# A change to a kernel

A Trainium2 kernel in raw Bass. Each change is traced through the code before it is run; then its result is given, and at the end why.

## The inputs

From the reference program:

~~~python
D_MODEL = 1024
BATCH = 1
SEQ = 256
DEPTH = 2
DEC_BATCH = 8
DEC_SEQ = 1
PAST_LEN = 1024
PAGE_SIZE = 128
GM_GROUPS = 4
GM_GROUP_DIM = D_MODEL // 16
W_A = GM_GROUPS * GM_GROUP_DIM
GM_CHUNK = 128
MLA_HEADS = 4
MLA_NOPE = 64
MLA_ROPE = 32
MLA_V = 64
MLA_Q_RANK = D_MODEL // 4
MLA_KV_RANK = D_MODEL // 8
W_B = MLA_HEADS * MLA_V
MLA_SCALE = (MLA_NOPE + MLA_ROPE) ** -0.5
ROPE_THETA = 10000.0
Q_BLOCK = 128
GDN_HEADS = 4
GDN_DK = 64
GDN_DV = 64
W_C = GDN_HEADS * GDN_DV
QKV_DIM = GDN_HEADS * (2 * GDN_DK + GDN_DV)
CONV_W = 4
GDN_CHUNK = 64
MEM_TOKENS = 256
MEM_HEADS = 4
MEM_DIM = 64
W_M = MEM_HEADS * MEM_DIM
N_BRANCH = 4
BR_WIDTH = 256
N_GROUPS = 4
EXPERTS_PER_GROUP = 8
N_EXPERTS = N_GROUPS * EXPERTS_PER_GROUP
TOP_K = 2
D_EXPERT = D_MODEL // 4
EPS = 1e-6
IN_SPLITS = (2 * W_A, MLA_Q_RANK, MLA_KV_RANK, MLA_ROPE, QKV_DIM, W_C, GDN_HEADS, GDN_HEADS, W_M, N_BRANCH * D_MODEL)
IN_DIM = sum(IN_SPLITS)
~~~

The reference program's inputs, by name, type and shape:

~~~text
x_prompt: float32 [1, 256, 1024]
mem_prompt: float32 [1, 256, 1024]
x_sample: float32 [8, 1, 1024]
cache_mla_ckv: float32 [2, 80, 128, 128]
cache_mla_kr: float32 [2, 80, 128, 32]
cache_mem_k: float32 [2, 8, 256, 4, 64]
cache_mem_v: float32 [2, 8, 256, 4, 64]
state_gdn: float32 [2, 8, 4, 64, 64]
state_conv: float32 [2, 8, 3, 768]
page_table: int32 [8, 8]
norm1_g: float32 [2, 1024]
w_in: float32 [2, 1024, 6312]
gm_norm_g: float32 [2, 256]
gm_ws: float32 [2, 4, 128, 128]
gm_b: float32 [2, 4, 128]
mla_cq_g: float32 [2, 256]
mla_w_uq: float32 [2, 256, 4, 96]
mla_qn_g: float32 [2, 64]
mla_qr_g: float32 [2, 32]
mla_ckv_g: float32 [2, 128]
mla_kr_g: float32 [2, 32]
mla_w_uk: float32 [2, 128, 4, 64]
mla_kn_g: float32 [2, 64]
mla_w_uv: float32 [2, 128, 4, 64]
gdn_conv_w: float32 [2, 4, 768]
gdn_a_log: float32 [2, 4]
gdn_dt_bias: float32 [2, 4]
gdn_out_g: float32 [2, 64]
mem_norm_g: float32 [2, 1024]
mem_w_kv: float32 [2, 1024, 512]
mem_qn_g: float32 [2, 64]
mem_kn_g: float32 [2, 64]
w_branch: float32 [2, 4, 256, 1024]
w_out: float32 [2, 1024, 1024]
norm2_g: float32 [2, 1024]
moe_wg: float32 [2, 1024, 4]
moe_bg: float32 [2, 4]
moe_we: float32 [2, 1024, 32]
moe_be: float32 [2, 32]
moe_w_gate: float32 [2, 32, 1024, 256]
moe_w_up: float32 [2, 32, 1024, 256]
moe_w_down: float32 [2, 32, 256, 1024]
~~~

## The kernel

This version passes the check below. Parts that the changes do not touch are left out, as marked.

~~~python
from contextlib import ExitStack
import numpy as np
import concourse.bass as bass
from concourse import mybir
F32 = mybir.dt.float32
F32R = mybir.dt.float32r
I32 = mybir.dt.int32
U32 = mybir.dt.uint32
ALU = mybir.AluOpType
ACT = mybir.ActivationFunctionType
AX = mybir.AxisListType
P = 128
D_MODEL = 1024
KT = D_MODEL // P
DEPTH = 2
NP_TOK = 256
NS_TOK = 8
T = NP_TOK + NS_TOK
CHUNKS = ((0, P), (P, P), (NP_TOK, NS_TOK))
# ... lines 20 to 22 left out
QK = HD + ROPE
# ... lines 24 to 28 left out
MEM = 256
# ... lines 30 to 57 left out
RANK_OF = {quad: r for r, quad in enumerate(ORDER)}
# ... lines 59 to 70 left out
GROUP_OF = {v: g for g, members in enumerate(GROUPS) for v in members}
# ... lines 72 to 74 left out
def plan():
    home, loads, last, uses = {}, [], {}, {}
    seen = {"base": 0, "spill": 0}
    for at, (v, j) in enumerate(PIECES):
# ... lines 79 to 93 left out
TM_V, TM_CKV, TM_KR, TM_BETA, TM_ALPHA, TM_W = 0, 256, 384, 416, 420, 424
FM_U, FM_CQ, FM_QKV, FM_ZG, FM_MQ, FM_N = 0, 2, 4, 10, 12, 14
# ... lines 96 to 106 left out
VEC_COLS = dict(g1=8, cq_g=2, conv=24, gdn_g=1, mq_g=1, memn_g=8, g2=8, ws0=2, b0=2, kn_g=1)
# ... lines 108 to 111 left out
VEC_W = _at
# ... lines 113 to 132 left out
    half = ROPE // 2
# ... lines 134 to 163 left out
def build(nc, A):
    with ExitStack() as top:
# ... lines 166 to 172 left out
        xT = alloc(top, "xT", [P, KT, T])
        hT = alloc(top, "hT", [P, KT, T])
        tm = alloc(top, "tm", [P, 3, TM_W])
        cst = alloc(top, "cst", [P, EXPERT_W])
        branch_cst = alloc(top, "branch_cst", [P, CONST_W - EXPERT_W])
        ones = alloc(top, "ones", [P, P])
        epsc = alloc(top, "epsc", [P, 1])
        idf = alloc(top, "idf", [P, NS_TOK])
        vec = alloc(top, "vec", [P, VEC_W])
        row = alloc(top, "row", [P, ROW_W])
        bank = [top.enter_context(nc.psum_tensor(f"bank{i}", [P, 512], F32)) for i in range(8)]
# ... lines 184 to 191 left out
        def V(name, i=0, n=1):
            return vec[:, VEC_AT[name] + i:VEC_AT[name] + i + n]
# ... lines 194 to 200 left out
            def sb(self, name, shape, dt=F32):
                return alloc(self.ctx, f"{self.name}_{name}", shape, dt)
# ... lines 203 to 218 left out
            def step(ins, name=default, wait=True):
                count[name] = count.get(name, 0) + 1
                ins.then_inc(ph.sem(name), 1)
                if wait:
                    eng.wait_ge(ph.sem(name), count[name])
# ... lines 224 to 235 left out
    pe.matmul(out, wh, xh, start=start, stop=False)
    pe.matmul(out, wh, xl, start=False, stop=False)
    return pe.matmul(out, wl, xh, start=False, stop=stop)
def project(nc, A, E, l, F):
    xT, hT, zT, tm, brT, ones, bank, C, V, R = (
        E[k] for k in ("xT", "hT", "zT", "tm", "brT", "ones", "bank", "C", "V", "R"))
    MIX_AT = 4
    with E["Phase"]("proj") as ph:
        S = ph.sem
        sq = ph.sb("sq", [P, KT, T])
        rstd = ph.sb("rstd", [P, T])
        wtm = ph.sb("wtm", [P, KT, TM_W])
        wfm = [ph.sb(f"wfm{i}", [P, KT, P]) for i in range(2)]
# ... lines 249 to 254 stand in the diff
        ws = ph.sb("ws", [P, H, P])
        bias = ph.sb("bias", [P, 2, P])
        mixed = ph.sb("mixed", [P, 2, T])
        few = ph.sb("few", [P, TM_W])
        pages = ph.sb("pages", [P, NS_TOK], I32)
        half = KT // 2
        @ph.b.sync
        def _(sp):
            if l == 0:
# ... lines 264 to 271 stand in the diff
            sp.dma_start(ws[:], A["gm_ws"][l]).then_inc(S("ws_loaded"), 16)
            sp.dma_start(E["branch_cst"][:], A["cst"][:, EXPERT_W:]).then_inc(S("cst_loaded"), 16)
            if l == 0:
                sp.dma_start(E["cst"][:], A["cst"][:, 0:EXPERT_W]).then_inc(S("cst_loaded"), 16)
                sp.dma_start(pages[:], A["pages"]).then_inc(S("cst_loaded"), 16)
            for g in range(2):
                sp.dma_start(bias[HD * g:HD * g + HD], A["gm_b"][l, g].partition_broadcast(HD))\
                    .then_inc(S("bias_loaded"), 16)
            with sp.Fori(1, FM_N // 2) as t:
                for i in range(2):
                    tile = A["w_fm"][l, 2 * t + i]
                    sp.wait_ge(S(f"w{i}_split"), t)
                    sp.dma_start(wfm[i][:], tile).then_inc(S(f"wfm{i}_loaded"), 16)
            for i in range(2):
                gate_load(sp, S, A, l, F, i, i)
            for i in range(2):
                sp.wait_ge(S(f"gw{i}_loaded"), 16)
            sp.wait_ge(S("cst_loaded"), 16 if l else 48)
            sp.wait_ge(S("v_ready"), 2)
            sp.dma_start(A["o_gv"][l], gv[0:NS_TOK, 2, :]).then_inc(S("v_stored"), 16)
            sp.wait_ge(S("v_stored"), 16)
        @ph.b.vector
        def _(dve):
            step = E["stepper"](ph, dve, "dve_step")
            tt = nc.vector.tensor_tensor
            if l == 0:
# ... lines 298 to 315 stand in the diff
                high_part(nc, hsp[0][:, ks], hT[:, ks]).then_inc(S("h_high"), 1)
            for i in range(2):
# ... lines 318 to 338 stand in the diff
            split(2)
            dve.wait_ge(S("vroot_ready"), 1)
            step(nc.vector.reciprocal(ss[:], ss[:]))
            step(tt(gv[:], gv[:], ss[:].unsqueeze(2).to_broadcast([P, 3, 256]), ALU.mult), "v_ready")
# ... lines 343 to 349 stand in the diff
                dve.wait_ge(S("mix_done"), c + 1)
                step(tt(mixed[:, :, c * P:c * P + P], bank[6 + c][:, 0:256].rearrange("p (a i) -> p a i", a=2),
                        bias[:], ALU.add))
            dve.wait_ge(S("vT_done"), 1)
            for a in range(2):
                step(nc.vector.tensor_scalar(mixed[:, a, NP_TOK:T], bank[0][:, NS_TOK * a:NS_TOK * a + NS_TOK],
# ... lines 356 to 371 stand in the diff
                    if c == 0:
                        pe.wait_ge(S("h_ready"), k + 1)
                    mm = pe.matmul(bank[1 + c][:, 0:TM_W], hT[:, k, P * c:P * c + P], wtm[:, k, :],
                                   start=k == 0, stop=k == KT - 1)
                mm.then_inc(S("tm_done"), 1)
            for k in range(KT):
                g = k % 4
                mm = pe.matmul(bank[3][32 * g:32 * g + 32, 0:TM_W], hT[:, k, T - 32:T], wtm[:, k, :],
                               start=k < 4, stop=k >= 4)
            mm.then_inc(S("tm_done"), 1)
            def tile(i):
                for k in range(KT):
                    mm = multiply_split(pe, bank[4 + i][:, 0:T], [w[:, k, :] for w in wsp[i]],
                                        [h[:, k, :] for h in hsp], start=k == 0, stop=k == KT - 1)
                mm.then_inc(S(f"fm{i}_done"), 1)
            def pair(t):
                for i in range(2):
# ... lines 389 to 394 stand in the diff
                tile(i)
# ... lines 396 to 401 stand in the diff
                pair(t)
            pe.wait_ge(S("v_ready"), 2)
            pe.wait_ge(S("ws_ready"), 1)
            for c in range(2):
                for g in range(H):
                    o = HD * (g % 2)
                    mm = pe.matmul(bank[6 + c][o:o + HD, P * (g // 2):P * (g // 2) + P],
                                   gv[:, c, HD * g:HD * g + HD], ws[:, g, :], start=True, stop=True)
                mm.then_inc(S("mix_done"), 1)
            for a in range(2):
                mm = pe.transpose(bank[0][:, NS_TOK * a:NS_TOK * a + NS_TOK], gv[0:NS_TOK, 2, P * a:P * a + P],
                                  C("ident")[0:NS_TOK, 0:NS_TOK])
            mm.then_inc(S("vT_done"), 1)
            with pe.Fori(MIX_AT, FM_N // 2) as t:
# ... lines 416 to 451 stand in the diff
    if used is not None:
        sp.wait_ge(S("gate_done"), used)
    sp.dma_start(F["wf"][slot][:], src).then_inc(S(f"gw{slot}_loaded"), 16)
def gate_multiply(pe, S, E, F, slot, loads, to, copied=None):
    if not isinstance(loads, int) or loads:
        pe.wait_ge(S(f"gw{slot}_loaded"), 16 * loads)
    if copied is not None:
        pe.wait_ge(S("gate_copied"), copied)
    for k in range(KT):
        mm = pe.matmul(E["bank"][to][:, 0:T], F["wf"][slot][:, k, :], E["hT"][:, k, :], start=k == 0,
                       stop=k == KT - 1)
    mm.then_inc(S("gate_done"), 1)
def gate_copy(nc, act, S, E, F, r, of):
    act.wait_ge(S("gate_done"), r + 1)
    at = F["at"] + r
    dst = F["gT"][:, at, :] if isinstance(at, int) else F["gT"][:, bass.ds(at, 1), :].squeeze(1)
    nc.scalar.copy(dst, E["bank"][of][:, 0:T]).then_inc(S("gate_copied"), 1)
def memory(nc, A, E, l, F):
    zT, brT, bank, C, V, R, ones = (E[k] for k in ("zT", "brT", "bank", "C", "V", "R", "ones"))
    with E["Phase"]("mem") as ph:
        S = ph.sem
        memT = F["memT"]
        sq = ph.sb("sq", [P, KT, MEM])
        rstd = ph.sb("rstd", [P, MEM])
# ... lines 476 to 489 left out
        pT = sq[:].rearrange("p k m -> p (k m)").rearrange("p (s h t) -> p s h t", s=2, h=H)
# ... lines 491 to 513 left out
        def _(pe):
# ... lines 515 to 517 left out
            for k in range(KT):
                mm = pe.matmul(bank[0][:, 0:MEM], ones[:], sq[:, k, :], start=k == 0, stop=k == KT - 1)
# ... lines 520 to 597 left out
        def _(act):
# ... lines 599 to 603 left out
            nc.scalar.activation(rstd[:], bank[0][:, 0:MEM], ACT.Sqrt, bias=E["epsc"][:], scale=1.0 / D_MODEL)\
                .then_inc(S("root_ready"), 1)
            act.wait_ge(S("qss_done"), 1)
            for t in range(2):
                nc.scalar.activation(qsq[:, t, :], bank[1 + t][:, 0:T], ACT.Sqrt, bias=E["epsc"][:],
                                     scale=1.0 / HD).then_inc(S("qroot_ready"), 1)
            gates(2, 3, 4, 5)
            act.wait_ge(S("kss_ready"), 1)
            nc.scalar.activation(kss[:], kss[:], ACT.Sqrt, bias=E["epsc"][:], scale=1.0 / HD)\
                .then_inc(S("kroot_ready"), 1)
            act.wait_ge(S("shift_s"), 1)
            nc.scalar.activation(scs[:], scs[:], ACT.Exp, scale=MEM_SCALE).then_inc(S("exps_done"), 1)
            act.wait_ge(S("sc_copied"), 4)
            nc.scalar.activation(sc[:], sc[:], ACT.Exp, scale=MEM_SCALE).then_inc(S("exp_done"), 1)
            gates(6, 7)
            for i in range(4):
                c, half = i // 2, i % 2
                act.wait_ge(S("pT_done"), i + 1)
                nc.scalar.copy(pT[:, half, :, P * c:P * c + P], bank[i][:].rearrange("p (h t) -> p h t", h=H))\
                    .then_inc(S("pT_copied"), 1)
        @ph.b.vector
        def _(dve):
            step = E["stepper"](ph, dve, "dve_step")
            step(nc.vector.tensor_tensor(sq[:], memT[:], memT[:], ALU.mult), "memsq_ready", wait=False)
            mq = zT[:, FM_MQ:FM_MQ + 2, :]
            step(nc.vector.tensor_tensor(qsq[:], mq, mq, ALU.mult), "qsq_ready")
            dve.wait_ge(S("root_ready"), 1)
            step(nc.vector.reciprocal(rstd[:], rstd[:]))
            for k in range(KT):
                step(nc.vector.scalar_tensor_tensor(memT[:, k, :], memT[:, k, :], V("memn_g", k), rstd[:],
                                                    ALU.mult, ALU.mult), "memh_ready", wait=False)
            dve.wait_ge(S("qroot_ready"), 2)
            step(nc.vector.reciprocal(qsq[:], qsq[:]), "q_ready")
            step(nc.vector.tensor_tensor(qT[:], mq, qsq[:], ALU.mult), "q_ready")
            step(nc.vector.tensor_scalar(qT[:], qT[:], V("mq_g"), None, ALU.mult), "q_ready")
# ... lines 639 to 651 left out
            step(nc.vector.reciprocal(kss[:], kss[:]))
# ... lines 653 to 667 left out
            step(nc.vector.reciprocal(sms[:], sms[:]))
# ... lines 669 to 680 left out
            step(nc.vector.reciprocal(sm[:], sm[:]))
# ... lines 682 to 705 left out
        sb = lambda name, shape, dt=F32: E["alloc"](both, f"mla_{name}", shape, dt)
# ... lines 707 to 718 left out
def rotate(step, nc, x, cos, sin, tmp, name="dve_step"):
    half = ROPE // 2
    x1, x2 = x[..., 0:half], x[..., half:ROPE]
    for i, (a, b) in enumerate(((x1, cos), (x2, sin), (x1, sin), (x2, cos))):
# ... lines 723 to 725 left out
def mla_prompt(nc, A, E, l, B, F):
    zT, tm, bank, C, V, R, ones = (E[k] for k in ("zT", "tm", "bank", "C", "V", "R", "ones"))
    q, kc, ckvn, latT, wuk = (B[k] for k in ("q", "kc", "ckvn", "latT", "wuk"))
    with E["Phase"]("mlap") as ph:
        S = ph.sem
# ... lines 731 to 733 left out
        sq = ph.sb("sq", [P, 3, H * QK])
# ... lines 735 to 759 left out
        def _(pool):
            pool.wait_ge(S("ids_ready"), 1)
            for n in range(NS_TOK):
                rows = bass.IndirectOffsetOnAxis(ap=B["ids"][:, n:n + 1], axis=0)
# ... lines 764 to 775 left out
        def _(pe):
# ... lines 777 to 780 left out
            for t in range(2):
                mm = pe.matmul(bank[0][:, 0:T], ones[:], cqs[:, t, :], start=t == 0, stop=t == 1)
# ... lines 783 to 785 left out
            for c, (t0, n) in enumerate(CHUNKS):
                mm = pe.transpose(bank[4][:, t0:t0 + n], ckvn[0:n, c, :], C("ident")[0:n, 0:n])
# ... lines 788 to 790 left out
            for c, (t0, n) in enumerate(CHUNKS):
                for t in range(2):
                    mm = pe.matmul(bank[1 + c][0:n, 0:H * QK], cqT[:, t, t0:t0 + n], wuq[:, t, :], start=t == 0,
# ... lines 794 to 798 left out
            for c, (t0, n) in enumerate(CHUNKS):
                mm = pe.matmul(bank[5 + c][0:n, 0:H * HD], ckvT[:, t0:t0 + n], wuk[:], start=True, stop=True)
# ... lines 801 to 850 left out
        def _(act):
            def gate(r, of):
                gate_copy(nc, act, S, E, F, r, of)
            eps = E["epsc"][:]
            act.wait_ge(S("cqss_done"), 1)
            nc.scalar.activation(cqs[:, 0, :], bank[0][:, 0:T], ACT.Sqrt, bias=eps, scale=1.0 / 256)\
                .then_inc(S("cqroot_ready"), 1)
            act.wait_ge(S("ckvss_ready"), 2)
            for i, n in enumerate((RANK, ROPE)):
                nc.scalar.activation(crs[:, :, i], crs[:, :, i], ACT.Sqrt, bias=eps, scale=1.0 / n)\
# ... lines 861 to 864 left out
            nc.scalar.copy(ckvT[:], bank[4][:, 0:T]).then_inc(S("ckvT_ready"), 1)
            act.wait_ge(S("zeroed"), 2)
            for c, (t0, n) in enumerate(CHUNKS):
                act.wait_ge(S("q_done"), c + 1)
                nc.scalar.copy(q[0:n, c, :], bank[1 + c][0:n, 0:H * QK]).then_inc(S("q_ready"), 1)
            act.wait_ge(S("qss_ready"), 2)
            for i, n in enumerate((HD, ROPE)):
                nc.scalar.activation(rs[:, :, H * i:H * i + H], rs[:, :, H * i:H * i + H], ACT.Sqrt, bias=eps,
                                     scale=1.0 / n).then_inc(S("qroot_ready"), 1)
            for c, (t0, n) in enumerate(CHUNKS):
                act.wait_ge(S("k_done"), c + 1)
                nc.scalar.copy(kc[0:n, c, :].rearrange("p (h e) -> p h e", h=H)[:, :, 0:HD],
# ... lines 877 to 879 left out
            nc.scalar.activation(krss[:], krss[:], ACT.Sqrt, bias=eps, scale=1.0 / HD).then_inc(S("kroot_ready"), 1)
            gate(2, 0)
            gate(3, 4)
            for c in range(2):
                act.wait_ge(S("qT_done"), c + 1)
                nc.scalar.copy(qT[:, :, P * c:P * c + P], bank[c][0:QK, :].rearrange("p (h t) -> p h t", h=H))\
                    .then_inc(S("qkT_ready"), 1)
            gate(4, 7)
            for c in range(2):
                act.wait_ge(S("kT_done"), c + 1)
                nc.scalar.copy(kT[:, :, P * c:P * c + P], bank[2 + c][0:QK, :].rearrange("p (h t) -> p h t", h=H))\
# ... lines 891 to 898 left out
            nc.scalar.copy(pT0[:, 0, :], bank[7][:]).then_inc(S("pT_ready"), 1)
            for s in range(2):
                act.wait_ge(S("pT_done"), s + 2)
                nc.scalar.copy(pT1[:, s, :], bank[s][:]).then_inc(S("pT_ready"), 1)
            gate(7, 3)
            for c in range(2):
                act.wait_ge(S("lat_done"), c + 1)
                nc.scalar.copy(latT[:, :, P * c:P * c + P], bank[2 + c][:].rearrange("p (h t) -> p h t", h=H))
        @ph.b.vector
        def _(dve):
# ... lines 909 to 915 left out
            cq = zT[:, FM_CQ:FM_CQ + 2, :]
            step(tt(cqs[:], cq, cq, ALU.mult), "cqsq_ready", wait=False)
            raw, rawr = tm[:, :, TM_CKV:TM_CKV + RANK], tm[:, :, TM_KR:TM_KR + ROPE]
            step(tt(sq[:, :, 0:RANK], raw, raw, ALU.mult), wait=False)
            step(tt(sq[:, :, RANK:RANK + ROPE], rawr, rawr, ALU.mult))
            step(red(crs[:, :, 0], sq[:, :, 0:RANK], AX.X, ALU.add), "ckvss_ready", wait=False)
            step(red(crs[:, :, 1], sq[:, :, RANK:RANK + ROPE], AX.X, ALU.add), "ckvss_ready", wait=False)
            dve.wait_ge(S("cqroot_ready"), 1)
            step(nc.vector.reciprocal(cqs[:, 1, :], cqs[:, 0, :]))
            for t in range(2):
                step(nc.vector.scalar_tensor_tensor(cqT[:, t, :], zT[:, FM_CQ + t, :], V("cq_g", t), cqs[:, 1, :],
                                                    ALU.mult, ALU.mult), "cq_ready", wait=False)
            dve.wait_ge(S("ckvroot_ready"), 2)
            step(nc.vector.reciprocal(crs[:], crs[:]))
# ... lines 930 to 940 left out
            q4, sq4 = (a.rearrange("p c (h e) -> p c h e", h=H) for a in (q[:], sq[:]))
            step(tt(sq[:], q[:], q[:], ALU.mult))
# ... lines 943 to 945 left out
            step(nc.vector.reciprocal(rs[:], rs[:]))
# ... lines 947 to 959 left out
            step(tt(sq[:, :, 0:256].rearrange("p c (h e) -> p c h e", h=H), kc4[:, :, :, 0:HD],
                    kc4[:, :, :, 0:HD], ALU.mult))
            step(red(krss[:], sq[:, :, 0:256].rearrange("p c (h e) -> p c h e", h=H), AX.X, ALU.add), "kss_ready",
                 wait=False)
            dve.wait_ge(S("kroot_ready"), 1)
            step(nc.vector.reciprocal(krss[:], krss[:]))
# ... lines 966 to 984 left out
            for i, (sc, n) in enumerate(((sc0, P), (sc1, NP_TOK))):
                dve.wait_ge(S(f"exp{i}_done"), 1)
                step(red(mx[:, i], sc[:], AX.X, ALU.add))
                step(nc.vector.reciprocal(mx[:, i], mx[:, i]))
                step(tt(sc[:], sc[:], mx[:, i].unsqueeze(2).to_broadcast([P, H, n]), ALU.mult), f"p{i}_ready",
                     wait=False)
def mla_decode(nc, A, E, l, B, F):
    brT, bank, C, V, ones = (E[k] for k in ("brT", "bank", "C", "V", "ones"))
# ... lines 993 to 995 left out
    with E["Phase"]("mlad") as ph:
        S = ph.sem
# ... lines 998 to 1021 left out
        def _(sp):
# ... lines 1023 to 1026 left out
            for i in range(2):
                sp.wait_ge(S(f"gw{i}_loaded"), 16)
        @ph.b.tensor
        def _(pe):
# ... lines 1031 to 1040 left out
            pe.matmul(bank[3][0:32, 0:1], sox[:].rearrange("p a b -> p (a b)"), ones[0:N, 0:1], start=True,
# ... lines 1042 to 1112 left out
        def _(act):
            for b in range(0, NPG // 4 + 4, 2):
                act.wait_ge(S("ckT_done"), b + 1)
                dst = ckT[:, 4 * b:4 * b + 4, :] if b < NPG // 4 else krT[:, (b - NPG // 4) // 2, 0:4, :]
                nc.scalar.copy(dst.rearrange("p a b -> p (a b)"), bank[4 + b % 4][:]).then_inc(S("ckT_even"), 1)
            for b in range(NPG // 2):
# ... lines 1119 to 1121 left out
                nc.scalar.activation(sqr[:, b % RAW, :], bank[4 + b % RAW][:], ACT.Square)\
                    .then_inc(S("squared"), 1)
            act.wait_ge(S("summed"), NPG // 2)
            nc.scalar.activation(ssq[:], ssq[:], ACT.Sqrt, bias=E["epsc"][:], scale=1.0 / HD)\
                .then_inc(S("root_ready"), 1)
            act.wait_ge(S("shift"), 1)
            nc.scalar.activation(sc[:], sc[:], ACT.Exp, bias=mx[:, 2:3], scale=MLA_SCALE).then_inc(S("exp_done"), 1)
            act.wait_ge(S("out_done"), 1)
            for t in range(2):
                nc.scalar.copy(brT[:, 2 + t, :], bank[t][:, 0:T])
        @ph.b.vector
        def _(dve):
# ... lines 1134 to 1143 left out
            step(nc.vector.tensor_scalar(qsT[0:HD].rearrange("p h n -> p (h n)"), bank[0][0:HD, 0:H * N],
                                         V("kn_g")[0:HD], None, ALU.mult), "qsT_ready", wait=False)
# ... lines 1146 to 1166 left out
            dve.wait_ge(S("root_ready"), 1)
            step(nc.vector.reciprocal(ssq[:], ssq[:]), "rinv_ready", wait=False)
# ... lines 1169 to 1171 left out
            for half in range(2):
                at = slice(512 * half, 512 * half + 512)
                dve.wait_ge(S("nope_done"), half + 1)
                group = slice(32 * half, 32 * half + 32)
# ... lines 1176 to 1190 left out
            step(nc.vector.reciprocal(mx[:, 0:1], mx[:, 0:1]))
# ... lines 1192 to 1199 left out
def gdn(nc, A, E, l, F):
    zT, tm, brT, bank, C, V, R, ones = (E[k] for k in ("zT", "tm", "brT", "bank", "C", "V", "R", "ones"))
# ... lines 1202 to 1204 left out
    with E["Phase"]("gdn") as ph:
        S = ph.sem
        y = ph.sb("y", [P, 6, T])
        sq = ph.sb("sq", [P, 4, T])
# ... lines 1209 to 1240 left out
        raw = zT[:, FM_QKV:FM_QKV + 6, :]
# ... lines 1242 to 1245 left out
        def _(sp):
# ... lines 1247 to 1263 left out
            for i in range(2):
                sp.wait_ge(S(f"gw{i}_loaded"), 8 * GDN_TILES)
            sp.wait_ge(S("stored"), 96)
        @ph.b.tensor
        def _(pe):
# ... lines 1269 to 1272 left out
            pe.wait_ge(S("sq_ready"), 1)
            for t in range(4):
                mm = pe.matmul(bank[t][:, 0:T], C("blk"), sq[:, t, :], start=True, stop=True)
            mm.then_inc(S("ss_done"), 1)
# ... lines 1277 to 1285 left out
            for j in range(2):
# ... lines 1287 to 1294 left out
                for h in range(H):
                    o, a, c = HD * (h % 2), h // 2, slice(P * j, P * j + P)
# ... lines 1297 to 1301 left out
            def fill(n, into):
                for _ in range(n):
                    r, k = filled["tile"], filled["k"]
                    if k == 0:
                        pe.wait_ge(S(f"gw{r % 2}_loaded"), 16 * (r // 2))
                        if r >= 10:
                            pe.wait_ge(S("gate_copied"), r - 1)
                    mm = pe.matmul(bank[into(r)][:, 0:T], F["wf"][r % 2][:, k, :], E["hT"][:, k, :], start=k == 0,
# ... lines 1310 to 1316 left out
            for j in range(2):
# ... lines 1318 to 1321 left out
                mm.then_inc(S(f"p1{j}_done"), 1)
                fill(KT // 2, early)
            for k in range(1, 7):
                for j in range(2):
# ... lines 1326 to 1330 left out
                    mm.then_inc(S(f"p1{j}_done"), 1)
                for j in range(2):
                    pe.wait_ge(S(f"p1{j}_copied"), k)
# ... lines 1334 to 1342 left out
                    mm.then_inc(S(f"xp{j}_done"), 1)
# ... lines 1344 to 1360 left out
            for j in range(2):
                c = slice(P * j, P * j + P)
# ... lines 1363 to 1409 left out
        def _(act):
            eps = E["epsc"][:]
# ... lines 1412 to 1417 left out
            nc.scalar.activation(zg[:], zT[:, FM_ZG:FM_ZG + 2, :], ACT.Silu)
            gates(3)
            act.wait_ge(S("ss_done"), 1)
            for t in range(4):
                nc.scalar.activation(sq[:, t, :], bank[t][:, 0:T], ACT.Sqrt, bias=eps).then_inc(S("roots_taken"), 1)
            gates(4)
            act.wait_ge(S("neg_ready"), 2)
            nc.scalar.activation(e1[:], e1[:], ACT.Exp, scale=-1.0).then_inc(S("e1_done"), 1)
# ... lines 1426 to 1429 left out
            for j in range(2):
# ... lines 1431 to 1433 left out
                nc.scalar.copy(bB[:, j].rearrange("p h t -> p (h t)"), bank[4 * j + 1][:]).then_inc(S("bB_done"), 1)
# ... lines 1435 to 1442 left out
            for k in range(1, 7):
                for j in range(2):
                    act.wait_ge(S(f"p1{j}_done"), k + 1)
                    nc.scalar.copy(P1[:, j].rearrange("p h t -> p (h t)"), bank[4 * j][:])\
                        .then_inc(S(f"p1{j}_copied"), 1)
            for j in range(2):
                act.wait_ge(S("kvT_done"), j + 1)
                nc.scalar.copy(kv[:, j], bank[j][:]).then_inc(S("kv_ready"), 1)
            gates(10, 11, 12, 13)
            act.wait_ge(S("oss_done"), 1)
            for t in range(2):
                nc.scalar.activation(osq[:, t, :], bank[t][:, 0:T], ACT.Sqrt, bias=eps, scale=1.0 / HD)\
# ... lines 1455 to 1457 left out
        def _(dve):
# ... lines 1459 to 1461 left out
            for t in range(6):
                step(ts(y[:, t, :], raw[:, t, :], V("conv", 18 + t), None, ALU.mult), wait=t == 5)
            for i in range(1, 4):
                for t in range(6):
                    step(stt(y[:, t, i:NP_TOK], raw[:, t, 0:NP_TOK - i], V("conv", 6 * (3 - i) + t),
                             y[:, t, i:NP_TOK], ALU.mult, ALU.add), wait=t == 5)
            dve.wait_ge(S("buf_loaded"), 16)
            for i in range(3):
                for t in range(6):
                    last = stt(y[:, t, NP_TOK:T], buf[:, t, i, :], V("conv", 6 * i + t), y[:, t, NP_TOK:T], ALU.mult,
# ... lines 1472 to 1477 left out
            step(tt(sq[:], y[:, 0:4, :], y[:, 0:4, :], ALU.mult), "sq_ready", wait=False)
            step(v.tensor_copy(e1[:, 0], tm[:, :, TM_BETA:TM_BETA + H]), "neg_ready")
            step(tt(gb[:, 1], tm[:, :, TM_ALPHA:TM_ALPHA + H], R("dt").unsqueeze(1).to_broadcast([P, 3, H]), ALU.add))
# ... lines 1481 to 1483 left out
            step(v.reciprocal(sq[:], sq[:]))
            step(stt(y[:, 0:2, :], y[:, 0:2, :], HD ** -0.5, sq[:, 0:2, :], ALU.mult, ALU.mult), "qk_ready",
                 wait=False)
            step(tt(y[:, 2:4, :], y[:, 2:4, :], sq[:, 2:4, :], ALU.mult), "qk_ready")
# ... lines 1488 to 1490 left out
            step(v.reciprocal(gb[:, 0], gb[:, 0]), "gb_ready")
# ... lines 1492 to 1494 left out
            step(v.reciprocal(sp1[:, 0], sp1[:, 0]))
# ... lines 1496 to 1528 left out
            def next_level(j, k):
                dve.wait_ge(S(f"p1{j}_done"), k)
# ... lines 1531 to 1537 left out
            for k in range(1, 7):
# ... lines 1539 to 1541 left out
                for j in range(2):
                    dve.wait_ge(S(f"xp{j}_done"), k)
# ... lines 1544 to 1550 left out
            for j in range(2):
                for h in range(H):
                    o, a = HD * (h % 2), h // 2
                    c = slice(P * j, P * j + P)
# ... lines 1555 to 1630 left out
def mix(nc, A, E, l, F):
    xT, brT, bank = (E[k] for k in ("xT", "brT", "bank"))
    g0, gT = F["g0"], F["gT"]
    with E["Phase"]("mix") as ph:
        S = ph.sem
# ... lines 1636 to 1641 left out
        sq = [ph.sb(f"sq{i}", [P, T]) for i in range(2)]
# ... lines 1643 to 1650 left out
        def _(sp):
            for i in range(4):
                sp.dma_start(wo[i][:], A["w_out"][l, i]).then_inc(S(f"wo{i}_loaded"), 16)
            sp.dma_start(wrt[:], A["w_rt"][l]).then_inc(S("wrt_loaded"), 16)
            with sp.Fori(1, KT // 2) as i:
                for s in range(2):
                    src = A["w_br"][l, 2 * i + s]
                    sp.wait_ge(S(f"p{s}_done"), 4 * i)
                    sp.dma_start(w[s][:], src).then_inc(S(f"w{s}_loaded"), 16)
# ... lines 1660 to 1666 left out
            for i in range(4):
                sp.wait_ge(S("o_done"), i + 1)
                sp.dma_start(wo[i][:], A["w_out"][l, 4 + i]).then_inc(S(f"wo{i}_loaded"), 16)
# ... lines 1670 to 1673 left out
        def _(pe):
            def pair(i):
                for s in range(2):
                    if not isinstance(i, int):
                        pe.wait_ge(S(f"w{s}_loaded"), 16 * i)
                        pe.wait_ge(S(f"p{s}_read"), 4 * i)
                    for b in range(4):
                        for k in range(2):
                            mm = pe.matmul(bank[4 * s + b][:, 0:T], w[s][:, 2 * b + k, :], brT[:, 2 * b + k, :],
                                           start=k == 0, stop=k == 1)
                        mm.then_inc(S(f"p{s}_done"), 1)
# ... lines 1685 to 1687 left out
            def follow(k):
                pe.wait_ge(S("sq_ready"), k + 1)
# ... lines 1690 to 1692 left out
                mm.then_inc(S("ss_done"), 1)
                pe.matmul(bank[RT_LOGITS][0:36, 0:T], wrt[:, k, :], xT[:, k, :], start=k == 0, stop=k == KT - 1)
                for part in range(2):
                    pe.wait_ge(S("split_ready"), 2 * k + part + 1)
                    if k:
                        pe.wait_ge(S(f"part{part}_copied"), 2 * k)
# ... lines 1699 to 1705 left out
            for dt in range(KT):
                i = dt % 4
                pe.wait_ge(S(f"wo{i}_loaded"), 16 * (dt // 4) + 16)
# ... lines 1709 to 1717 left out
        def _(act):
# ... lines 1719 to 1724 left out
            nc.scalar.activation(warm[:], E["epsc"][:], ACT.Sqrt).then_inc(S("root_here"), 1)
            act.wait_ge(S("tail_set"), 1)
            for k in range(KT):
                at = slice(P * k, P * k + P)
                for part in range(2):
                    act.wait_ge(S(f"part{part}_turned"), k + 1)
                    nc.scalar.copy(xTM[:, 2 * part:2 * part + 2, at],
                                   bank[2 + part][:, 0:2 * P].rearrange("p (c d) -> p c d", c=2))\
                        .then_inc(S(f"part{part}_copied"), 1)
                    nc.scalar.copy(xTM[32 * part:32 * part + NS_TOK, 4, at], bank[2 + part][0:NS_TOK, 2 * P:3 * P])\
                        .then_inc(S(f"part{part}_copied"), 1)
        @ph.b.vector
        def _(dve):
            tt = nc.vector.tensor_tensor
            def pair(i):
                for s in range(2):
                    dt = 2 * i + s
                    dve.wait_ge(S("gates_ready"), dt + 1)
                    for b in range(4):
                        g = gates(dt, b, 1).squeeze(1)
                        dve.wait_ge(S(f"p{s}_done"), 4 * i + b + 1)
                        tt(g, g, bank[4 * s + b][:, 0:T], ALU.mult).then_inc(S(f"p{s}_read"), 1)
                    dve.wait_ge(S(f"p{s}_read"), 4 * i + 4)
                    lo, hi = gates(dt, 0, 2), gates(dt, 2, 2)
                    tt(lo, lo, hi, ALU.add).then_inc(S("halved"), 1)
                    dve.wait_ge(S("halved"), dt + 1)
                    a, b = (gates(dt, x, 1).squeeze(1) for x in range(2))
                    out = mixT[:, dt, :] if isinstance(dt, int) else mixT[:, bass.ds(dt, 1), :].squeeze(1)
                    tt(out, a, b, ALU.add).then_inc(S("mix_ready"), 1)
# ... lines 1754 to 1761 left out
            for dt in range(KT):
                dve.wait_ge(S("o_done"), dt + 1)
                tt(xT[:, dt, :], xT[:, dt, :], bank[dt % 2][:, 0:T], ALU.add).then_inc(S("x_ready"), 1)
                dve.wait_ge(S("x_ready"), dt + 1)
                if dt >= 2:
                    dve.wait_ge(S("ss_done"), dt - 1)
                tt(sq[dt % 2][:], xT[:, dt, :], xT[:, dt, :], ALU.mult).then_inc(S("sq_ready"), 1)
# ... lines 1769 to 1771 left out
                high_part(nc, high, xT[:, dt, :]).then_inc(S("split_ready"), 1)
                dve.wait_ge(S("split_ready"), 2 * dt + 1)
                low_part(nc.vector, low, xT[:, dt, :], high).then_inc(S("split_ready"), 1)
# ... lines 1775 to 1788 left out
    E = dict(E, zT=reused[:, 0:z].rearrange("p (k t) -> p k t", k=FM_N),
             brT=hold[:, 0:HOLD_G0].rearrange("p (k t) -> p k t", k=8))
# ... lines 1791 to 1793 left out
    mla(nc, A, E, l, dict(F, gT=g0, at=0, spare=reused[:, z + 2 * w:]))
    F.update(gT=hold[:, HOLD_GT:HOLD_WBR].rearrange("p (k t) -> p k t", k=GATE_TILES - MLA_TILES),
             memT=reused[:, z + 2 * w:].rearrange("p (k m) -> p k m", k=KT))
    gdn(nc, A, E, l, dict(F, at=0))
    F.update(wbr=[hold[:, HOLD_WBR + w * i:HOLD_WBR + w * i + w].rearrange("p (k n) -> p k n", k=8) for i in range(2)])
    memory(nc, A, E, l, dict(F, at=GDN_TILES))
    xTM = E["alloc"](across, "xTM", [P, 5, D_MODEL], F32R, "right")
    half = TILE // 2
# ... lines 1802 to 1809 left out
def moe(nc, A, E, l):
    xT, hT, tm, xTM, ones, bank, C, V, R = (E[k] for k in ("xT", "hT", "tm", "xTM", "ones", "bank", "C", "V", "R"))
# ... lines 1812 to 1816 left out
    with E["Phase"]("moe") as ph:
        S = ph.sem
# ... lines 1819 to 1831 left out
        rtok = ph.sb("rtok", [P, 3])
# ... lines 1833 to 1837 left out
        both = flat[:, 1252:1348]
# ... lines 1839 to 1854 left out
        scale = ph.sb("scale", [P, 2, 2])
# ... lines 1856 to 1871 left out
        def _(sp):
# ... lines 1873 to 1878 left out
            for v, j, slot, release in [LOADS[4], *LOADS[8:]]:
# ... lines 1880 to 1887 left out
                for g in range(4):
                    if kind == "base":
                        into, src = ring[slot][g], A["w_x"][l, 4 * b + g, i][:, at]
                        sp.dma_start(into, src).then_inc(S(f"w{slot}_loaded"), 16)
                    else:
                        e, used = held[g]
                        sp.dma_start(ring[slot][g][:], A["w_x"][l, e, i][:, at], cond=used)\
                            .then_inc(S(f"w{slot}_loaded"), 16)
            if l == DEPTH - 1:
                for d in range(KT):
                    sp.wait_ge(S("added"), KT * (len(GROUPS) - 1) + d + 1)
                    sp.dma_start(A["o_x"][:, d, :], xT[:, d, :]).then_inc(S("x_stored"), 16)
                sp.wait_ge(S("x_stored"), 16 * KT)
        @ph.b.tensor
        def _(pe):
            ident = C("ident")
            pe.wait_ge(S("lgT_ready"), 1)
            pe.wait_ge(S("root_ready"), 3)
# ... lines 1906 to 1948 left out
            def weights_here(v, j):
                slot, use = HOME[v, j]
                if use > (slot in IN_MIX):
                    pe.wait_ge(S(f"w{slot}_loaded"), 64 * (use - (slot in IN_MIX)))
# ... lines 1953 to 2039 left out
        def _(act):
            act.wait_ge(S("root_set"), 1)
            for c, (t0, n) in enumerate(CHUNKS):
                nc.scalar.activation(root[0:n, c:c + 1], bank[RT_SQUARES + c][0:n, 0:1], ACT.Sqrt,
                                     bias=E["epsc"][0:n], scale=1.0 / D_MODEL).then_inc(S("root_ready"), 1)
# ... lines 2045 to 2069 left out
            def result(v):
# ... lines 2071 to 2073 left out
                for h in range(2):
                    nc.scalar.copy(high[:, v % 2, COLS * h:COLS * h + COLS], bank[4 + h][:]).then_inc(S("high_ready"), 1)
            def row_out(r, of):
                act.wait_ge(S("spread_done"), r + 1)
                nc.scalar.copy(rows[:, r, :], bank[of][:, 0:T]).then_inc(S("rows_ready"), 1)
# ... lines 2079 to 2112 left out
        def _(dve):
            step = E["stepper"](ph, dve, "dve_step")
            vec = nc.vector
            tt, ts, stt, red = vec.tensor_tensor, vec.tensor_scalar, vec.scalar_tensor_tensor, vec.tensor_reduce
            step(vec.memset(root[:], 1.0), "root_set", wait=False)
            step(vec.tensor_copy(lgT[:], bank[RT_LOGITS][0:36, 0:T]), "lgT_ready", wait=False)
            step(vec.memset(lg[:], 0.0))
            dve.wait_ge(S("root_ready"), 3)
# ... lines 2121 to 2157 left out
            step(ts(xrep, ones[0:NE, :], ncnt[:, 1:2], float(W), ALU.mult, ALU.mult), "xrep_ready", wait=False)
# ... lines 2159 to 2180 left out
            step(vec.tensor_copy(spilt[:, :, 0:2], tok[:, :, 0:2]), wait=False)
# ... lines 2182 to 2211 left out
            def add(group, d):
# ... lines 2213 to 2216 left out
                tt(xT[:, d, :], xT[:, d, :], bank[6 + d % 2][:, 0:T], ALU.add).then_inc(S("added"), 1)
# ... lines 2218 to 2234 left out
            step(vec.tensor_copy(wt[:, 0], rtok[:]), wait=False)
# ... lines 2236 to 2269 left out
def arrange(I):
# ... lines 2271 to 2276 left out
    fm = np.concatenate([cols("u", 256), cols("cq", 256), cols("qkv", 768), cols("zg", 256), cols("mq", 256)], -1)
# ... lines 2278 to 2336 left out
    A = {n: nc.dram_tensor("in_" + n, a.shape, mybir.dt.from_np(a.dtype), kind="ExternalInput").ap()
         for n, a in arrays.items()}
    for n, shape in OUTS.items():
        A[n] = nc.dram_tensor(n, shape, F32, kind="ExternalOutput").ap()
    build(nc, A)
    return restore(run_bass_kernel_spmd(nc, [{"in_" + n: a for n, a in arrays.items()}], core_ids=[0]).results[0])
~~~

## The check

Each version is built for the chip and then run in the instruction-level simulator with its race detector on. The run must end, and the outputs must be finite and agree with the reference within bounds. A version can fail by a data race, a semaphore race, a deadlock, NaN or inf, wrong values, a read of memory that it has not written, or a refusal by the build. The simulator fills memory that was never written with NaN and refuses most reads of bytes that still belong to an earlier tile. The race detector takes semaphore waits and drains, with what follows from them, as order. Queue order serves between TensorE's matmuls and transposes, except in the row-tile case below; on another engine it does not order a compute instruction's write after an earlier compute instruction's read, whatever the distance. It also counts as data races, when nothing orders them, two engines on one PSUM bank and 32-partition quadrant, reads included; two matmuls from different row tiles of one tiling mode into one bank and quadrant; and two Pool instructions in which different Q7 cores both read or both write the same 16 partitions, the cores being counted from each operand's start partition. A wait on an engine's compute instruction covers its earlier compute instructions. Most reads of SBUF or PSUM bytes last written under another tensor's name are refused, padding included.

## Change 1, to the kernel above

~~~diff
--- before.py
+++ after.py
@@ -249,6 +249,7 @@
         wsp = [[ph.sb(f"wsp{i}{part}", [P, KT, P], F32R) for part in range(2)] for i in range(2)]
         hsp = [ph.sb(f"hsp{part}", [P, KT, T], F32R) for part in range(2)]
         uT = ph.sb("uT", [P, 2, T])
+        rtok = ph.sb("rtok", [P, 3])
         gv = ph.sb("gv", [P, 3, 256])
         gsq = ph.sb("gsq", [P, 3, 256])
         ss = ph.sb("ss", [P, 3])
@@ -264,8 +265,8 @@
                 for i in range(2):
                     ks = slice(half * i, half * i + half)
                     sp.dma_start(xT[:, ks], A["xT"][:, ks]).then_inc(S(f"x{i}_loaded"), 16)
+            sp.dma_start(E["vec"][:], A["vec"][l]).then_inc(S("vec_loaded"), 16)
             sp.dma_start(wtm[:], A["w_tm"][l]).then_inc(S("wtm_loaded"), 16)
-            sp.dma_start(E["vec"][:], A["vec"][l]).then_inc(S("vec_loaded"), 16)
             for i in range(2):
                 sp.dma_start(wfm[i][:], A["w_fm"][l, i]).then_inc(S(f"wfm{i}_loaded"), 16)
             sp.dma_start(E["row"][:], A["row"][l].partition_broadcast(P)).then_inc(S("row_loaded"), 16)
@@ -298,18 +299,13 @@
                 nc.vector.memset(ones[:], 1.0)
                 nc.vector.memset(E["epsc"][:], EPS)
                 nc.vector.memset(tm[:], 0.0).then_inc(S("set"), 1)
-            for i in range(2):
-                ks = slice(half * i, half * i + half)
-                if l == 0:
-                    dve.wait_ge(S(f"x{i}_loaded"), 16)
-                tt(sq[:, ks], xT[:, ks], xT[:, ks], ALU.mult).then_inc(S("sq_ready"), 1)
-            dve.wait_ge(S("root_ready"), 1)
-            nc.vector.reciprocal(rstd[:], rstd[:]).then_inc(S("rstd_ready"), 1)
-            dve.wait_ge(S("rstd_ready"), 1)
+            nc.vector.memset(rtok[:], 1.0).then_inc(S("rtok_set"), 1)
             dve.wait_ge(S("vec_loaded"), 16)
             for k in range(KT):
-                nc.vector.scalar_tensor_tensor(hT[:, k, :], xT[:, k, :], V("g1", k), rstd[:], ALU.mult,
-                                               ALU.mult).then_inc(S("h_ready"), 1)
+                if l == 0 and k % half == 0:
+                    dve.wait_ge(S(f"x{k // half}_loaded"), 16)
+                nc.vector.tensor_scalar(hT[:, k, :], xT[:, k, :], V("g1", k), None, ALU.mult)\
+                    .then_inc(S("h_ready"), 1)
             dve.wait_ge(S("h_ready"), KT)
             for i in range(2):
                 ks = slice(half * i, half * i + half)
@@ -318,21 +314,31 @@
                 ks = slice(half * i, half * i + half)
                 dve.wait_ge(S("h_high"), i + 1)
                 low_part(nc.vector, hsp[1][:, ks], hT[:, ks], hsp[0][:, ks]).then_inc(S("h_split"), 1)
+            def normed(t, i):
+                dve.wait_ge(S(f"fm{i}_done"), t + 1)
+                tt(zT[:, 2 * t + i, :], bank[4 + i][:, 0:T], rstd[:], ALU.mult).then_inc(S(f"fm{i}_copied"), 1)
             def split(t):
                 for i in range(2):
-                    if not isinstance(t, int) or t > 0:
+                    if t > 0:
                         dve.wait_ge(S(f"fm{i}_done"), t)
                     dve.wait_ge(S(f"wfm{i}_loaded"), 16 * t + 16)
                     high_part(nc, wsp[i][0][:], wfm[i][:]).then_inc(S(f"w{i}_high"), 1)
                     dve.wait_ge(S(f"w{i}_high"), t + 1)
                     low_part(nc.vector, wsp[i][1][:], wfm[i][:], wsp[i][0][:]).then_inc(S(f"w{i}_split"), 1)
+                    if t > 0:
+                        normed(t - 1, i)
             split(0)
+            dve.wait_ge(S("root_ready"), 4)
+            step(nc.vector.reciprocal(rtok[:], rtok[:]), "rtok_ready", wait=False)
+            step(nc.vector.reciprocal(rstd[:], rstd[:]))
             dve.wait_ge(S("ws_loaded"), 16)
             dve.wait_ge(S("cst_loaded"), 16 if l else 48)
             if l == 0:
                 step(nc.vector.tensor_scalar(E["idf"][:], pages[:], float(SUB), C("sub"), ALU.mult, ALU.add))
             tt(ws[:], ws[:], C("tri").unsqueeze(1).to_broadcast([P, H, P]), ALU.mult).then_inc(S("ws_ready"), 1)
             split(1)
+            dve.wait_ge(S("tm_done"), 3)
+            step(tt(hT[:], hT[:], rstd[:].unsqueeze(1).to_broadcast([P, KT, T]), ALU.mult))
             dve.wait_ge(S("gelu_done"), 1)
             step(tt(gsq[:], gv[:], gv[:], ALU.mult))
             step(nc.vector.tensor_reduce(ss[:], gsq[:], AX.X, ALU.add), "ss_ready", wait=False)
@@ -343,7 +349,7 @@
             dve.wait_ge(S("row_loaded"), 16)
             step(tt(gv[:], gv[:], R("gm_g").unsqueeze(1).to_broadcast([P, 3, 256]), ALU.mult), "v_ready",
                  wait=False)
-            with dve.Fori(3, MIX_AT + 1) as t:
+            for t in range(3, MIX_AT + 1):
                 split(t)
             dve.wait_ge(S("bias_loaded"), 32)
             for c in range(2):
@@ -356,16 +362,14 @@
                                              V("ws0", a), V("b0", a), ALU.mult, ALU.add))
             dve.wait_ge(S("u_ready"), 1)
             step(tt(brT[:, 0:2, :], mixed[:], uT[:], ALU.mult))
-            with dve.Fori(MIX_AT + 1, FM_N // 2) as t:
+            for t in range(MIX_AT + 1, FM_N // 2):
                 split(t)
+            for i in range(2):
+                normed(FM_N // 2 - 1, i)
         @ph.b.tensor
         def _(pe):
             if l == 0:
                 pe.wait_ge(S("set"), 1)
-            for k in range(KT):
-                pe.wait_ge(S("sq_ready"), 1 + 2 * k // KT)
-                mm = pe.matmul(bank[0][:, 0:T], ones[:], sq[:, k, :], start=k == 0, stop=k == KT - 1)
-            mm.then_inc(S("ss_done"), 1)
             pe.wait_ge(S("wtm_loaded"), 16)
             for c in range(2):
                 for k in range(KT):
@@ -389,6 +393,15 @@
                     pe.wait_ge(S(f"w{i}_split"), t + 1)
                     pe.wait_ge(S(f"fm{i}_copied"), t)
                     tile(i)
+            pe.wait_ge(S("sq_ready"), 2)
+            for k in range(KT):
+                mm = pe.matmul(bank[0][:, 0:T], ones[:], sq[:, k, :], start=k == 0, stop=k == KT - 1)
+            mm.then_inc(S("ss_done"), 1)
+            for c, (t0, n) in enumerate(CHUNKS):
+                for k in range(KT):
+                    mm = pe.matmul(bank[6 + c % 2][0:n, c // 2:c // 2 + 1], sq[:, k, t0:t0 + n], ones[:, 0:1],
+                                   start=k == 0, stop=k == KT - 1)
+                mm.then_inc(S("ss_done"), 1)
             pe.wait_ge(S("h_split"), 2)
             for i in range(2):
                 pe.wait_ge(S(f"w{i}_split"), 1)
@@ -396,6 +409,7 @@
                 if i == 0:
                     pe.wait_ge(S("cst_loaded"), 16 if l else 48)
                     pe.wait_ge(S("few_copied"), 1)
+                    pe.wait_ge(S("root_ready"), 1)
                     pe.matmul(bank[0][0:NS_TOK, 0:TM_W], C("last8"), few[:], start=True, stop=True)\
                         .then_inc(S("few_done"), 1)
             with pe.Fori(1, MIX_AT) as t:
@@ -416,36 +430,38 @@
                 pair(t)
         @ph.b.scalar
         def _(act):
+            for i in range(2):
+                ks = slice(half * i, half * i + half)
+                if l == 0:
+                    act.wait_ge(S(f"x{i}_loaded"), 16)
+                nc.scalar.activation(sq[:, ks], xT[:, ks], ACT.Square).then_inc(S("sq_ready"), 1)
+            act.wait_ge(S("tm_done"), 3)
+            nc.scalar.copy(few[:], bank[3][:, 0:TM_W]).then_inc(S("few_copied"), 1)
             if l == 0:
                 act.wait_ge(S("set"), 1)
+            act.wait_ge(S("rtok_set"), 1)
             act.wait_ge(S("ss_done"), 1)
             nc.scalar.activation(rstd[:], bank[0][:, 0:T], ACT.Sqrt, bias=E["epsc"][:],
                                  scale=1.0 / D_MODEL).then_inc(S("root_ready"), 1)
+            for c, (t0, n) in enumerate(CHUNKS):
+                act.wait_ge(S("ss_done"), 4)
+                nc.scalar.activation(rtok[0:n, c:c + 1], bank[6 + c % 2][0:n, c // 2:c // 2 + 1], ACT.Sqrt,
+                                     bias=E["epsc"][0:n], scale=1.0 / D_MODEL).then_inc(S("root_ready"), 1)
+            act.wait_ge(S("rtok_ready"), 1)
             for c in range(2):
-                act.wait_ge(S("tm_done"), c + 1)
-                nc.scalar.copy(tm[:, c, :], bank[1 + c][:, 0:TM_W]).then_inc(S("tm_copied"), 1)
-            act.wait_ge(S("tm_done"), 3)
-            nc.scalar.copy(few[:], bank[3][:, 0:TM_W]).then_inc(S("few_copied"), 1)
+                nc.scalar.activation(tm[:, c, :], bank[1 + c][:, 0:TM_W], ACT.Copy, scale=rtok[:, c:c + 1])\
+                    .then_inc(S("tm_copied"), 1)
             act.wait_ge(S("few_done"), 1)
-            nc.scalar.copy(tm[0:NS_TOK, 2, :], bank[0][0:NS_TOK, 0:TM_W]).then_inc(S("tm_copied"), 1)
+            nc.scalar.activation(tm[0:NS_TOK, 2, :], bank[0][0:NS_TOK, 0:TM_W], ACT.Copy,
+                                 scale=rtok[0:NS_TOK, 2:3]).then_inc(S("tm_copied"), 1)
             act.wait_ge(S("tm_copied"), 3)
             nc.scalar.activation(gv[:], tm[:, :, TM_V:TM_V + 256], ACT.Gelu).then_inc(S("gelu_done"), 1)
-            def pair(t):
-                for i in range(2):
-                    act.wait_ge(S(f"fm{i}_done"), t + 1)
-                    nc.scalar.copy(zT[:, 2 * t + i, :] if isinstance(t, int)
-                                   else zT[:, bass.ds(2 * t + i, 1), :].squeeze(1), bank[4 + i][:, 0:T])\
-                        .then_inc(S(f"fm{i}_copied"), 1)
-            pair(0)
             for i in range(2):
                 act.wait_ge(S(f"fm{i}_copied"), 1)
             nc.scalar.activation(uT[:], zT[:, FM_U:FM_U + 2, :], ACT.Gelu).then_inc(S("u_ready"), 1)
-            pair(1)
             act.wait_ge(S("ss_ready"), 1)
             nc.scalar.activation(ss[:], ss[:], ACT.Sqrt, bias=E["epsc"][:], scale=1.0 / 256)\
                 .then_inc(S("vroot_ready"), 1)
-            with act.Fori(2, FM_N // 2) as t:
-                pair(t)
 MLA_TILES, GDN_TILES = 8, 16
 def gate_load(sp, S, A, l, F, slot, tile, used=None):
     src = A["w_gate"][l, tile]
~~~

### Trace

**Step 1. The hunks in order.**
- A new SBUF tensor `rtok` [P, 3] is added to the phase.
- The `vec` load moves ahead of the `wtm` load on the same queue.
- DVE: squares and the early reciprocal go. `rtok` is memset. `hT` becomes x·g1 without rstd.
- DVE: `normed(t, i)` multiplies bank 4+i by `rstd` into `zT` and increments `fm{i}_copied`. `split(t)` calls it for t-1. After `split(0)` come `root_ready` 4 and two reciprocals. After `split(1)`, `hT` is scaled in place.
- Two DVE `Fori` loops become Python loops, and a final `normed(6, i)` is added.
- PE: the sum of squares moves behind the tm matmuls, and three column sums go into banks 6 and 7. `root_ready` 1 is awaited before the few matmul.
- ACT: Square makes `sq`, few is copied earlier, four Sqrts run, and tm copies use `scale=rtok`. The `zT` copies are gone.

**Step 2. Is the algebra intact?** rstd depends on the token alone. tm rows are tokens, so a per-partition scale `rtok[:, c:c+1]` fits. zT columns are tokens, so multiplying [P, T] by `rstd` fits. The third tm chunk holds tokens 256..263 at partitions 0..7. Its sums come from `sq[:, k, 256:264]` into `bank[6][0:8, 1:2]`, then `rtok[0:8, 2:3]`, which matches. Later gates read `E["hT"]` in later phases and find it scaled. Inside this phase the fm tiles read `hsp`, unscaled, and are normed once. No value is scaled twice.

**Step 3. Start of DVE and ACT, l = 0.** DVE waits `vec_loaded`, then x0 at k=0 and x1 at k=4, covering halves 0:4 and 4:8. ACT waits x0 and x1 for the same halves. Both engines only read xT. PE waits `h_ready` k+1 for each k in chunk 0, reaching 8, so chunk 1 and the bank 3 matmuls are covered. At l = 1 no x wait exists; how the phases are separated stands in lines left out.

**Step 4. PSUM of the sums.** PE waits `sq_ready` 2, writes bank 0, increments `ss_done` to 1, then bank 6 col 0 (2), bank 7 col 0 (3), bank 6 col 1 (4). Could ACT read bank 6 while PE writes its second group? ACT's loop waits `ss_done` 4 before each read, so all three are finished. The bank 0 read after `ss_done` 1 can overlap PE only on banks 4, 6 and 7. The start of the c=2 group clears bits in bank 6 quadrant 0; as the Trainium skill's PSUM page says, data stays, and the col 0 group is already complete.

**Step 5. Bank reuse.** The few matmul overwrites bank 0 with start. Its old reader is ACT's rstd Sqrt, which increments `root_ready` to 1, and PE waits 1. The mix writes banks 6 and 7 after `v_ready` 2; DVE produced that after `root_ready` 4, so ACT's reads there are behind it. The bank 0 transposes follow `v_ready`, which follows `gelu_done`, which follows the few read.

**Step 6. rtok and rstd.** DVE's memset covers all of `rtok` and gives `rtok_set`; ACT waits it and writes columns 0, 1 and eight rows of 2. DVE waits `root_ready` 4, so the reciprocal over [P, 3] reads only written bytes: rows 8..127 of column 2 hold 1.0. ACT waits `rtok_ready` 1 before using it as scale. The rstd reciprocal is a `step` with its wait, so both later readers on DVE see the finished result; the skill's warning on Vector read-after-write is met.

**Step 7. In-place hT write.** Readers are PE's tm matmuls, plus `high_part` and `low_part` on DVE. PE is closed by `tm_done` 3. For DVE's own reads queue order does not suffice. PE waits `h_split` 2 before tile 0, and DVE's `split(1)` waits `fm0_done` 1, so both low parts, and the high parts before them, are ordered. The write stands.

**Step 8. The fm chain by hand.** 
- t=0: DVE splits with loads at 16. PE runs tiles 0 and 1, with few between them; few needs `few_copied`, which ACT gives after `tm_done` 3 and before any DVE reciprocal.
- t=1: DVE waits `fm0_done` 1 and `wfm0_loaded` 32 (SP sends it after `w0_split` 1), splits, then `normed(0, 0)` sets `fm0_copied` 1. PE `pair(1)` wants `w0_split` 2 and `fm0_copied` 1: both arrive.
- t=4: DVE wants `fm0_done` 4, from pair(3), which needs `fm0_copied` 3 from `split(3)`. Then DVE waits `mix_done`; PE needs only `v_ready` 2 and `ws_ready`, both already given.
- t=6: `fm0_done` 6, load 112 from the last SP trip, `normed(5, i)`. Then `normed(6, i)` waits `fm_done` 7 and writes zT 12 and 13, the last of 14.

No wait points forward. The bank 4+i write by PE is held by `fm{i}_copied` t, the wsp overwrite by `fm{i}_done` t.

**Step 9. ACT against DVE for cycles.** ACT order: Square, few, ss, roots, `rtok_ready`, tm, `few_done`, gelu, `fm_copied` 1, uT, `ss_ready`. DVE gives `rtok_ready` after `split(0)`, and `fm_copied` 1 in `split(1)`, before it waits `gelu_done`. DVE then gives `ss_ready`, does `split(2)`, and waits `vroot_ready`. `split(2)` needs pair(1) and the `wfm` loads at 48. It drains. uT reads zT 0:2 after `fm0_copied` and `fm1_copied` 1, which now cover DVE's writes.

**Step 10. ones, epsc, tm.** PE waits `set` first at l=0. ACT waits `set` before epsc and before writing tm. Square and the few copy run before it but touch none of those. The three tm copies follow `tm_done` 3, and reads of banks 1 and 2 have no PE writer left.

**Step 11. Operand legality.** `normed` has one PSUM and one SBUF input, both from partition 0. The hT multiply broadcasts rstd over KT, a zero step in the free dimension. The column sums have one moving column of fp32, a form already used in `mla_decode`. `ACT.Copy` with a [P, 1] scale: the skill's ScalarE page allows pointer scale in general, but says Copy gets special operand handling without detail. This is the one builder question left. `rtok` itself holds 12 bytes a partition.

**Step 12. Precision.** x·g1 split into high and low parts keeps relative accuracy, and scaling after the sum changes only rounding. No cancellation is added.

**Step 13. Weighing.** No fault was found. The riskiest new access is the in-place scaling of `hT`, closed by `dve.wait_ge(S("tm_done"), 3)` together with the `fm0_done` wait in `split(1)`. The residual doubt is the Copy activation with a pointer scale. The forecast is a pass.

Verdict before the run: it passes the check (chance of passing: 85 in 100).

### Result

The version passed the check. It also gave the right result on a Trainium2 chip.

## Why change 1 passed

A near version failed with a data race:

~~~text
PsumBankConflict: PSUM bank conflict (core 0): Activation READ(bank6) and the earlier PE WRITE(bank6) both use PSUM bank 6, partitions 0-31, and nothing orders them: the earlier instruction is PE instruction #50 and engine Activation is only synchronized with PE instructions through #40.
Prior Instruction I-316 :  PE Matmult out=[dt.float32@bank6_set+1:[[512, 8], [1, 1]]] in=[dt.float32@ones_set:[[128, 128], [1, 1]], dt.float32@proj_sq_set+520:[[2112, 128], [1, 8]]] start_tensor_calc=False stop_tensor_calc=False tile_size=(128, 32) tile_position=(0, 0) 
[cut]
~~~

From that version to this one (the hunks that bear on the fault; 6 others are left out):

~~~diff
--- before.py
+++ after.py
@@ -448,5 +445,5 @@
                                  scale=1.0 / D_MODEL).then_inc(S("root_ready"), 1)
             for c, (t0, n) in enumerate(CHUNKS):
-                act.wait_ge(S("ss_done"), c + 2)
+                act.wait_ge(S("ss_done"), 4)
                 nc.scalar.activation(rtok[0:n, c:c + 1], bank[6 + c % 2][0:n, c // 2:c // 2 + 1], ACT.Sqrt,
                                      bias=E["epsc"][0:n], scale=1.0 / D_MODEL).then_inc(S("root_ready"), 1)
~~~

The tightest place is bank 6, which holds two of the three column sums. With `bank[6 + c % 2][0:n, c // 2:c // 2 + 1]`, chunk 0 writes bank 6 column 0 and chunk 2 writes bank 6 column 1 on partitions 0 to 7, the same 32-partition quadrant. PE raises `ss_done` to 2, 3 and 4 as the three groups end. ACT waits `act.wait_ge(S("ss_done"), 4)` before every read, so no PE write to bank 6 is open when ACT reads column 0.

The near version had `act.wait_ge(S("ss_done"), c + 2)`. At c = 0 that wait is met by 2, while PE may still run the chunk 2 matmuls. The message names this: Activation reads bank6, and the PE Matmult I-316 writes one column at `bank6_set+1` on 8 partitions, from 8 columns of squares at `proj_sq_set+520` and one column of `ones`, and nothing orders the two on partitions 0-31. Offset 520 is 2 × 264 − 8, that is k = 1, token 256: a chunk 2 matmul. Disjoint columns do not help. The deciding rule is in the message and in the PSUM skill page: two engines on one bank and quadrant need an order, whatever the address.

The trace in hindsight. The forecast was right. Step 4 decided it: it names the bank 6 sharing, the counts 1 to 4 and the wait for 4, which is the protection the near version lacked. Step 5 closes the later reuse of banks 0, 6 and 7. Step 8 closes the `normed` chain. The doubt of step 11, a Copy activation with a [P, 1] scale, is settled by the build, the simulator pass and the right result on the chip. Step 3 left the order between phases at l = 1 to left-out lines; the pass settles it for the simulator's check.

To carry over. When a change puts several small matmul results into one PSUM bank and quadrant, check that the first read by another engine waits for the last write to that bank and quadrant, or that the writes after its own column's group wait for that read.
